# A change to a kernel

A Trainium2 kernel in Tile. Each change is traced through the code before it is run; then its result is given, and at the end why.

## The inputs

From the reference program:

~~~python
D_MODEL = 2048
BATCH = 1
SEQ = 512
DEPTH = 1
PLE_DIM = 256
A_HEADS = 16
A_KV_GROUPS = 4
A_REP = A_HEADS // A_KV_GROUPS
HEAD_DIM = 64
A_WIDTH = A_HEADS * HEAD_DIM
A_KV_WIDTH = A_KV_GROUPS * HEAD_DIM
CMP_LEN = 32
CMP_STRIDE = 16
CMP_RATIO = CMP_LEN // CMP_STRIDE
SEL_BLOCK = 64
SEL_TOP_N = 16
WINDOW = 512
Q_BLOCK = 128
FORCE_BONUS = 1000.0
B_WIDTH = D_MODEL // 2
B_GROUPS = 8
B_GROUP_DIM = B_WIDTH // B_GROUPS
B_CHUNK = 128
N_BRANCHES = 2
NEG = -1e30
EPS = 1e-6
IN_SPLITS = [A_WIDTH,
             6 * A_KV_WIDTH,
             3 * A_HEADS,
             A_WIDTH,
             2 * B_WIDTH,
             B_WIDTH,
             N_BRANCHES * D_MODEL]
IN_WIDTH = int(sum(IN_SPLITS))
SPLIT_IDX = [int(c) for c in np.cumsum(IN_SPLITS)[:-1]]
kernel_name = "hybrid_nsa_gmlp_gated_block"
_drawn_inputs = setup_inputs
def setup_inputs(seed: int = 0) -> dict:
    key = jax.random.key(seed)
    ks = jax.random.split(key, 24)
    f32 = jnp.float32
    nrm = lambda k, shape, sc: jax.random.normal(k, shape, f32) * sc
    L = DEPTH
    return {
        "x": nrm(ks[0], (BATCH, SEQ, D_MODEL), 1.0),
        "p": nrm(ks[1], (DEPTH, BATCH, SEQ, PLE_DIM), 1.0),
        "norm_g": 1.0 + nrm(ks[2], (L, D_MODEL), 0.05),
        "w_in": nrm(ks[3], (L, D_MODEL, IN_WIDTH), D_MODEL ** -0.5),
        "cmp_pe_k": nrm(ks[4], (L, CMP_LEN, HEAD_DIM), 0.1),
        "cmp_w1_k": nrm(ks[5], (L, CMP_LEN, HEAD_DIM, HEAD_DIM), (CMP_LEN * HEAD_DIM) ** -0.5),
        "cmp_w2_k": nrm(ks[6], (L, HEAD_DIM, HEAD_DIM), HEAD_DIM ** -0.5),
        "cmp_pe_v": nrm(ks[7], (L, CMP_LEN, HEAD_DIM), 0.1),
        "cmp_w1_v": nrm(ks[8], (L, CMP_LEN, HEAD_DIM, HEAD_DIM), (CMP_LEN * HEAD_DIM) ** -0.5),
        "cmp_w2_v": nrm(ks[9], (L, HEAD_DIM, HEAD_DIM), HEAD_DIM ** -0.5),
        "ln_v_g": 1.0 + nrm(ks[10], (L, B_WIDTH), 0.05),
        "ln_v_b": nrm(ks[11], (L, B_WIDTH), 0.02),
        "sgu_w": nrm(ks[12], (L, B_GROUPS, B_CHUNK, B_CHUNK), B_CHUNK ** -0.5),
        "sgu_b": 1.0 + nrm(ks[13], (L, B_GROUPS, B_CHUNK), 0.05),
        "w_up_a": nrm(ks[14], (L, A_WIDTH, D_MODEL), A_WIDTH ** -0.5),
        "w_up_b": nrm(ks[15], (L, B_WIDTH, D_MODEL), B_WIDTH ** -0.5),
        "w_out": nrm(ks[16], (L, D_MODEL, D_MODEL), D_MODEL ** -0.5),
        "w_ple": nrm(ks[17], (L, PLE_DIM, D_MODEL), PLE_DIM ** -0.5),
        "w_ple_gate": nrm(ks[18], (L, D_MODEL, D_MODEL), D_MODEL ** -0.5),
        "final_g": 1.0 + nrm(ks[19], (D_MODEL,), 0.05),
    }
def setup_inputs(seed=0):
    import zlib
    import numpy as np
    out = dict(_drawn_inputs(seed))
    spreads = {}
    factors = {'norm_g': 2.693,
     'cmp_pe_k': 8.0,
     'cmp_w1_k': 4.451,
     'cmp_w2_k': 4.421,
     'cmp_pe_v': 21.044,
     'ln_v_g': 8.0,
     'ln_v_b': 33.621,
     'sgu_b': 6.026}
    for name, (base, spread) in spreads.items():
        noise = np.random.default_rng([zlib.crc32(name.encode()), seed]).standard_normal(out[name].shape)
        drawn = base * np.exp(spread * noise) if base else spread * noise
        out[name] = __import__('jax').numpy.asarray(drawn.astype(out[name].dtype))
    for name, factor in factors.items():
        out[name] = (out[name] * factor).astype(out[name].dtype)
    return out
~~~

## The kernel

This version passes the check below. Parts that the changes do not touch are left out, as marked.

~~~python
import math
from collections import deque
from contextlib import ExitStack
from functools import partial
import numpy as np
import concourse.bass as bass
import concourse.tile as tile
from concourse import mybir
from concourse._compat import with_exitstack
from concourse.masks import make_identity
F32 = mybir.dt.float32
F32R = mybir.dt.float32r
# ... lines 13 to 17 left out
P = 128
S = 512
D = 2048
TT = S // P
# ... lines 22 to 24 left out
HD = 64
# ... lines 26 to 61 left out
def probe(nc, banks, w, f, ident):
    lo, up = slice(0, 64), slice(64, 128)
    rows = (lo, up)
# ... lines 65 to 67 left out
    def turns(n):
        for i in range(n):
            for b, h in zip((0, 1), rows):
                nc.tensor.transpose(banks[b][:, i * 64:i * 64 + 64], f[h, i * P:i * P + P], ident[h, h])
    def rows_64(n):
        for i in range(n):
            for b, h in zip((0, 1), rows):
# ... lines 75 to 84 left out
def kernel_body(ctx: ExitStack, tc: tile.TileContext, x, p, norm_g, w_in,
# ... lines 86 to 95 left out
    stream = ctx.enter_context(tc.tile_pool(name="stream", bufs=3))
# ... lines 97 to 146 left out
    def high(hi, src, scale=None):
# ... lines 148 to 151 left out
    def low(hi, lo, src, scale=None):
# ... lines 153 to 157 left out
    def split(hi, lo, src, scale=None, later=False):
# ... lines 159 to 167 left out
    last_sub, before, spots = [], [], {}
# ... lines 169 to 192 left out
    def add_job(job):
# ... lines 194 to 197 left out
        if job.kind == "S":
# ... lines 199 to 208 left out
            if job.reload:
                first = [("b11", 0), ("b12", 0)] + [(t, j) for j in range(1, half // 2) for t in ("b12", "b11")]
                for tag, j in first + [(t, j) for t in ("b22", "b11'", "b21") for j in range(half // 2)]:
# ... lines 212 to 237 left out
        first = 0
        while first < job.kt:
            n = min(job.per_load, job.kt - first)
            li = add_load("raw", weights(job, first, n, job.c0), n, job.cols)
            for k in range(first, first + n, job.per_sub):
                last_sub[li] = len(subs)
                subs.append((job, k, min(job.per_sub, first + n - k), (li, first)))
            first += n
    raw, parts = {}, {}
# ... lines 247 to 249 left out
    def load_to(i):
        while state["loads"] <= min(i, len(loads) - 1):
            tag, src, n, cols = loads[state["loads"]]
            if tag == "raw":
                t = stream.tile([P, n, cols], F32, tag="raw", name="raw")
# ... lines 255 to 319 left out
    def split_to(i, more=1, lows=True):
        while state["high"] < len(subs):
# ... lines 322 to 326 left out
            if job.kind == "S" and narrow(job, k):
                hi = [stream.tile([P, job.cols], F32R, tag="hi", name="hi", bufs=4) for _ in range(2)]
# ... lines 329 to 338 left out
            else:
                hi = stream.tile([P, n, job.cols], F32R, tag="hi", name="hi", bufs=4)
# ... lines 341 to 347 left out
        while state["low"] <= min(i, state["high"] - 1):
            job, k, n, ld = subs[state["low"]]
            pt = parts[state["low"]]
            if job.kind == "S" and narrow(job, k):
                pt[1] = [stream.tile([P, job.cols], F32R, tag="lo", name="lo") for _ in range(2)]
# ... lines 353 to 361 left out
            else:
                pt[1] = stream.tile([P, n, job.cols], F32R, tag="lo", name="lo")
# ... lines 364 to 380 left out
    def slow_one():
# ... lines 382 to 387 left out
    def pop():
        state["late"] += state["rate"]
        while state["late"] >= 1:
            state["late"] -= 1
            slow_one()
# ... lines 393 to 570 left out
    def parts_later(hi, lo, src, then=None, at=deferred):
        def second():
# ... lines 573 to 575 left out
        def first():
            high(hi, src)
            (lows_behind if at is behind else deferred).append(second)
        at.append(first)
    stores = {"6": [], "3": []}
    third = {}
    def h_chunk(c, temps, homes):
# ... lines 583 to 591 left out
        def put_7(src):
            o = [(stream if c == 3 else third["p"]).tile([P, 2, 256], F32R, tag=tag, name="h_" + tag, bufs=n if c == 3 else 1)
# ... lines 594 to 638 left out
    def turn_k(b, hf):
# ... lines 640 to 644 left out
        sl, rows = slice(256 * hf, 256 * hf + 256), (slice(0, 64), slice(64, 128))
        for a in range(2):
            for e in range(2):
                nc.scalar.copy(ob_h[rows[e], kk(b, 2 * a + e), sl], ps[rows[e], a * 256:a * 256 + 256])
        def lows():
            for a in range(2):
                for e in range(2):
                    g = kk(b, 2 * a + e)
                    nc.vector.tensor_tensor(out=ob_l[rows[e], g, sl], in0=ps[rows[e], a * 256:a * 256 + 256],
                                            in1=ob_h[rows[e], g, sl].bitcast(F32), op=ALU.subtract)
# ... lines 655 to 679 left out
    qs, held = {}, []
# ... lines 681 to 741 left out
    dram = ctx.enter_context(tc.tile_pool(name="dram", bufs=1, space=bass.MemoryType.DRAM))
# ... lines 743 to 780 left out
    u_dram, vn_dram, zb_dram = (dram.tile([S, 1024], F32, name=n) for n in ("u_d", "vn_d", "zb_d"))
    mix = {}
# ... lines 783 to 799 left out
    def evac_quad(final, place=None, tiles=True, then=None, negate=False):
        keep = {}
        def e(p, ps):
            if p in "156":
                tag, pool, bufs = {"1": ("s1", quad["pool"], 2), "5": ("hi", stream, 4), "6": ("lo", stream, 3)}[p]
# ... lines 805 to 835 left out
            else:
                for t in range(2):
# ... lines 838 to 840 left out
                    final(2 + t, 0, stream.tile([P, 512], F32, tag="hi", name="c21", bufs=4) if tiles else None, ps[t])
# ... lines 842 to 854 left out
    def final_u(t, c, o, src):
        nc.scalar.activation(o, src, AF.Gelu_apprx_tanh)
        later(lambda: nc.gpsimd.dma_start(u_dram[block(t, c)], o))
# ... lines 858 to 877 left out
    def final_zb(t, c, o, src):
        g = mix["pool"].tile([P, 512], F32, tag="v", name="g", bufs=2)
        nc.scalar.activation(g, src, AF.Tanh, scale=0.5)
        def rest():
            nc.vector.scalar_tensor_tensor(out=o, in0=g, scalar=1.0, in1=src, op0=ALU.add, op1=ALU.mult)
            nc.gpsimd.dma_start(zb_dram[block(t, c)], o)
# ... lines 884 to 942 left out
    def evac_out(p, ps):
        added = {"1": 0, "2": 0, "7": 2, "4": 2, "6": 2}.get(p)
        negated = {"1": 0, "7": 2, "5": 2, "3": 0}.get(p)
        for t in range(2 if negated is not None else 0):
            o = stream.tile([P, 512], F32, tag="hi", name="term", bufs=4)
# ... lines 948 to 999 left out
    def evac_wide(p, ps, cb):
        if p in "256":
            for t in range(2):
                tag, pool, n = ("s1", quad["pool"], 2) if p == "6" and cb else ("lo", stream, 3) if p == "6" else ("hi", stream, 4)
# ... lines 1004 to 1006 left out
        if p in "137":
# ... lines 1008 to 1010 left out
            if cb:
                background.extend([nothing] * (4 * (q == "a")) + finish_rows(q))
# ... lines 1013 to 1015 left out
    def finish_last(t, ps):
        x2, ple = (wide_rows(n)[:, t, :512] for n in ("xd", "pled"))
        sg = stream.tile([P, 512], F32, tag="hi", name="sg", bufs=4)
# ... lines 1019 to 1047 left out
    def end_row(ps):
        xd, ple = wide_rows("xd")[:, 0, 512:], wide_rows("pled")[:, 0, 512:]
        mean_to(2, 1)
        sg = stream.tile([P, 512], F32, tag="hi", name="sg", bufs=4)
# ... lines 1052 to 1056 left out
    def keep_half(ps):
        o = keeps["side"] = stream.tile([P, 512], F32, tag="lo", name="kept", bufs=3)
# ... lines 1059 to 1072 left out
    def last_halves(ps, cols):
        xc, xd = (wide_rows(n) for n in ("xc", "xd"))
        r2, r3 = rest[:, 2:3], rest[:, 3:4]
        sg = stream.tile([P, 512], F32, tag="hi", name="sg", bufs=4)[:, cols]
        if not cols.start:
            keeps["o"] = stream.tile([P, 512], F32, tag="lo", name="weighed", bufs=3)
# ... lines 1079 to 1105 left out
    with tc.tile_pool(name="xin", bufs=4, side="right") as xin:
# ... lines 1107 to 1196 left out
    def weight_sum(job, q, p, first, second):
# ... lines 1198 to 1203 left out
        return [lambda: nc.gpsimd.dma_start(o, of(first)),
                lambda: nc.gpsimd.dma_start(o, of(second), accum_op=ALU.add)]
    slow.extend(lambda r=slice(t * P, t * P + P): nc.gpsimd.dma_start(x2_dram[r, 512:1024], x[r, 512:1024]) for t in range(TT))
    summed = [j for j in jobs if j.sums]
    for group in (summed[0:2], summed[2:3], summed[3:4]):
        for p, first, second in (("5", "b12", "b11"), ("7", "b22", "b12"), ("6", "7", "b11"), ("4", "6", "b21")):
            chains = [weight_sum(job, q, p, first, second) for job in group for q in range(job.kt // 4)]
# ... lines 1211 to 1232 left out
    with tc.tile_pool(name="cmp", bufs=1) as cmp:
# ... lines 1234 to 1269 left out
        for n in range(2):
            src = b[:, n * NCMP:(n + 1) * NCMP].rearrange("p (s o e) -> p e o s", s=2, o=8)
            for e, rows in enumerate((slice(0, 64), slice(64, 128))):
                h, l = (tok[rows, :, n, i, 0, NCMP:] for i in range(2))
                high(h, src[rows, e])
                deferred.append(partial(low, h, l, src[rows, e]))
# ... lines 1276 to 1289 left out
        for n, (rows, other) in enumerate(sides):
            for m in range(8):
# ... lines 1292 to 1296 left out
                if m == 7:
                    nc.tensor.matmul(hid[n][:, :2 * width], wh, both, start=False, stop=True)
                    nc.scalar.copy(moved_b[rows], hid[n][other, :2 * width])
                    nc.scalar.copy(moved_a[rows], hid[n][rows, width:2 * width])
# ... lines 1301 to 1308 left out
        for n, (rows, _) in enumerate(sides):
            nc.vector.tensor_tensor(out=moved_a[rows], in0=hid[n][rows, :width], in1=moved_a[rows], op=ALU.add)
# ... lines 1311 to 1360 left out
    slots = []
# ... lines 1362 to 1434 left out
        lo = att.tile([P, S], F32R, tag="ptl", name="ptl", bufs=3)
        split(hi[:, :w], lo[:, :w], b[:, :w], later=True)
        moved[s, bi] = (hi, lo)
    def values(s, bi):
# ... lines 1439 to 1441 left out
        hi, lo = moved.pop((s, bi))
# ... lines 1443 to 1445 left out
        for e, (j, k) in enumerate(bl[bi]):
            w = vt[:, br[j], k, g]
            first = br[j] == 0 and bi == 0 and e == 0
            last = br[j] == 1 and bi == len(bl) - 1 and e == len(bl[bi]) - 1
            nc.tensor.matmul(o, w, hi[:, e * 256:e * 256 + 256], start=first, stop=False)
# ... lines 1451 to 1487 left out
    def cmp_parts(g):
        for r in range(4):
            rows, cols = slice(32 * r, 32 * r + 32), slice((r % 2) * HD, (r % 2) * HD + HD)
            h, l = (vcb[rows, j, cols] for j in (0, 1 + r // 2))
            nc.gpsimd.tensor_copy(h, vc[rows, g])
            nc.gpsimd.tensor_tensor(out=l, in0=vc[rows, g], in1=h.bitcast(F32), op=ALU.subtract)
# ... lines 1494 to 1597 left out
        for at, e in enumerate(events):
# ... lines 1599 to 1619 left out
    mix["pool"] = ph_mix.enter_context(tc.tile_pool(name="mix", bufs=1))
    tmp_pool.update(p=quad["pool"], n=3, tag="hs")
    load_next()
    wn, ws = ([mix["pool"].tile([P, 4, P], F32, tag=tags[i], name=n, bufs=2 if tags == "vv" else 1) for i in range(2)]
              for n, tags in (("wn", "vv"), ("ws", ("g0", "g1"))))
    tri = mix["pool"].tile([P, P], F32, tag="w", name="tri")
# ... lines 1626 to 1638 left out
    def put_steps(w, c, dst, scale, negated=False):
        def put(n, tags, places, sl=slice(0, 512)):
            def f():
                width = sl.stop - sl.start
                h = mix["pool"].tile([P, S], F32R, tag=tags[0], name="pt_" + tags[0], bufs=2 if tags[0] == "v" else 1)
                if len(tags) == 2:
                    l = mix["pool"].tile([P, S], F32R, tag=tags[1], name="pt_" + tags[1])
# ... lines 1646 to 1668 left out
    def oa_chunk(c):
        w = {}
        def load():
            for n, f in (("1", c), ("2", c + 4)):
                w[n] = mix["pool"].tile([P, S], F32, tag="v", name="oa_f", bufs=2)
                nc.gpsimd.dma_start(w[n], o32_dram[:, f])
        put, sums_13, sums_24 = put_steps(w, c, oa_dram, 0.5)
        return ([load] + 5 * [nothing] + [put("2", ("g0", "g1"), (5, 6))] + 3 * [nothing]
                + [put("1", ("g0",), (0,), lo_t), sums_13, sums_24, put("1", ("g1",), (2, 4)), nothing, put("2", ("g0",), (3, 1))])
    def nothing():
# ... lines 1679 to 1681 left out
    def merged_sums():
# ... lines 1683 to 1685 left out
        def parts(hi, lo, src, scale=None):
# ... lines 1687 to 1689 left out
            c = k // 2
            if c not in wholes:
                wholes[c] = ring(c, F32).rearrange("p h (a t) -> p h a t", a=2)
            nc.scalar.mul(wholes[c][:, :, k % 2], b.rearrange("p (h t) -> p h t", h=2), scale)
        def first(k, b, scale):
            o = wholes[(k - 8) // 2][:, 1, k % 2]
            deferred.append(lambda: nc.vector.scalar_tensor_tensor(out=o, in0=b[:, hi_t], scalar=scale, in1=o,
                                                                   op0=ALU.mult, op1=ALU.subtract))
        def third(c):
            _, _, a21, a11 = halves(c)
            thirds[c] = stream.tile([P, 2, 256], F32, tag="lo", name="third")
            sub(thirds[c], a11, a21)
        def second(c):
            _, _, s1, s2 = halves(c)
            add(s2, s2, s1)
        def fourth(c):
            _, k2, s4, s2 = halves(c)
            sub(s4, s2, act_h(k2, lo_t))
            sub(s4, s4, act_l(k2, lo_t))
        def parts_7(c):
            k1 = halves(c)[0]
            parts(act_h(k1, hi_t), act_l(k1, hi_t), thirds[c])
        def parts_of_sum(p, at, scale=None):
            def f(c):
                k1 = halves(c)[0]
                parts(sum_part(p, k1, lo_t), sum_part(p, k1, hi_t), halves(c)[at], scale)
            return f
        plan = [[] for _ in range(28)]
        for c in range(4):
            for f, piece in ((second, 9 + c),
                             (parts_of_sum("6", 3, -1.0), 10 + c), (parts_of_sum("5", 2), 14 + c), (fourth, 18 + c),
                             (parts_of_sum("3", 2), 20 + c)):
                plan[piece].append(partial(f, c))
        cs = (2, 3, 0, 1)
        sevens = [lambda n=n: [f(cs[n - i]) for i, f in ((1, parts_7), (0, third)) if 0 <= n - i < 4] for n in range(5)]
        return whole, first, sevens, [lambda fs=fs: [f() for f in fs] for fs in plan]
    def s4_chunk(c, new_sum=new_sum):
        k1, k2 = slice(2 * c, 2 * c + 2), slice(2 * c + 8, 2 * c + 10)
        w = {}
        def first():
            o = w["o"] = new_sum()
            sub(o, act_h(k2, lo_t), sum_part("6", k1, lo_t))
            sub(o, o, sum_part("6", k1, hi_t))
        def second():
            o = w["o"]
            add(o, o, act_l(k2, lo_t))
            parts_later(sum_part("3", k1, lo_t), sum_part("3", k1, hi_t), o)
        return [first, second]
    nc.gpsimd.memset(tri, 1.0)
    nc.gpsimd.affine_select(out=tri, in_=tri, pattern=[[1, P]], compare_op=ALU.is_ge, fill=0.0,
                            base=0, channel_multiplier=-1)
    state["pops"] = 1.33
    fill(20)
    b = bank("o", "ps_b")
    nc.tensor.transpose(b[:, :P], bn, ident)
    nc.vector.tensor_copy(sgu_bt, b[:, :8])
    fill(4)
    for hf in range(2):
        b = bank("o", "ps_w")
        for j in range(4):
            nc.tensor.transpose(b[:, j * P:j * P + P], wn[hf][:, j], ident)
        nc.vector.tensor_tensor(out=ws[hf], in0=b.rearrange("p (g t) -> p g t", g=4),
                                in1=tri.unsqueeze(1).to_broadcast([P, 4, P]), op=ALU.mult)
        nc.gpsimd.dma_start(ws_dram[:, 4 * hf:4 * hf + 4], ws[hf])
        fill(4)
    for c in range(4):
        background.extend(oa_chunk(c))
    finish("vn")
    state.update(rate=0.5, step=0)
    fill(4 * 22)
    state["rate"] = 0
    assert not background
    finish("zb")
    assert not background
    def aggregate():
        for t in range(TT):
            nc.vector.bn_aggr(mv[:, t], bst[:, t])
        nc.scalar.activation(sd, mv[:, :, 1], AF.Sqrt, bias=eps_t)
        nc.vector.reciprocal(sd, sd)
        nc.vector.scalar_tensor_tensor(out=shift, in0=mv[:, :, 0], scalar=-1.0, in1=sd, op0=ALU.mult, op1=ALU.mult)
# ... lines 1770 to 1777 stand in the diff
            nc.gpsimd.dma_start(w["w"], ws_dram[:, g])
            grab("v", vn_dram, "v", 2)
            w["n"] = mix["pool"].tile([P, 2, P], F32, tag="g1", name="mix_n")
# ... lines 1781 to 1788 stand in the diff
            nc.vector.tensor_tensor(out=w["l"], in0=w["v"], in1=w["h"].bitcast(F32), op=ALU.subtract)
        def normal():
            for t in range(TT):
                nc.scalar.activation(w["v"][:, t], w["v"][:, t], AF.Identity, scale=sd[:, t:t + 1], bias=shift[:, t:t + 1])
        def affine():
            w["p"] = stream.tile([P, 2, P], F32R, tag="hi", name="mix_p", bufs=4)
            nc.scalar.copy(w["p"][:, 0], w["w"])
            for i, op in enumerate((ALU.mult, ALU.add)):
                nc.vector.tensor_tensor(out=w["v"], in0=w["v"], in1=w["n"][:, i].unsqueeze(1).to_broadcast([P, TT, P]), op=op)
            nc.vector.tensor_tensor(out=w["p"][:, 1], in0=w["w"], in1=w["p"][:, 0].bitcast(F32), op=ALU.subtract)
        def spatial():
            b = bank(quad["spare"], "ps_sv")
            for n, (i, v) in enumerate(((0, "h"), (0, "l"), (1, "h"))):
                nc.tensor.matmul(b, w["p"][:, i], w[v].rearrange("p t c -> p (t c)"), start=n == 0, stop=n == 2)
            def gate():
                u, z = (w[n].rearrange("p t c -> p (t c)") for n in "uz")
                nc.vector.scalar_tensor_tensor(out=u, in0=b, scalar=sgu_bt[:, g:g + 1], in1=u, op0=ALU.add, op1=ALU.mult)
                nc.vector.tensor_tensor(out=u, in0=u, in1=z, op=ALU.mult)
            deferred.append(gate)
        def turn():
            b = bank(quad["spare"], "ps_ob")
            for t in range(TT):
                nc.tensor.transpose(b[:, t * P:t * P + P], w["u"][:, t], ident)
            def keep():
                if g < 4:
                    o = both["1"] = stream.tile([P, S], F32, tag="lo", name="ob_f", bufs=3)
                else:
                    o = both["2"] = mix["pool"].tile([P, S], F32, tag="v", name="ob_f", bufs=2)
                nc.scalar.mul(o, b, 0.5)
            deferred.append(keep)
        return [first, slow_one, nothing, slow_one, normal, nothing, affine, second,
                slow_one, nothing if g < 4 else slow_one, spatial, slow_one, nothing, turn]
    def group_pair(c):
        both = {}
        put, sums_13, sums_24 = put_steps(both, c, ob_dram, None, negated=True)
        def sums_put():
            sums_24()
            put("1", ("g0",), (2, 4))()
        return (group(c, both) + group(c + 4, both) + [nothing, put("2", ("g0", "g1"), (5, 6)), nothing, nothing,
                put("1", ("v",), (0,), lo_t), sums_13, sums_put, nothing, put("2", ("g1",), (3, 1)), nothing])
    background.append(aggregate)
    for c in range(4):
        background.extend(group_pair(c))
    state["pops"] = 1.42
    state["rate"] = 0
    for q in range(3):
        finish(f"m{q}")
    fill(4 * 8)
    def load_slot(slot, src, i, t):
        t = t.rearrange("p a s -> p (a s)").rearrange("p (h k s) -> p h k s", h=2, k=4)
        nc.gpsimd.dma_start(t, src[:, i])
        slot["1563724"[i]] = t
    load_oa, load_ob = partial(load_slot, oa_slot, oa_dram), partial(load_slot, ob_slot, ob_dram)
    for i in range(2):
        load_oa(i, ob_h[:, 4 * i:4 * i + 4])
    fill(4 * 8)
    for i in range(2):
        load_oa(2 + i, ob_l[:, 4 * i:4 * i + 4])
    for i in range(2):
        load_oa(4 + i, new_s4(i))
    finish("m3")
    assert not background and not slow
    ph_mix.close()
    xp = ctx.enter_context(tc.tile_pool(name="xp", bufs=1, side="right"))
    def new_x(dtype=F32):
        t = xp.tile([P, 4, S], dtype, tag="x", name="x")
        return t
    load_oa(6, new_x(F32R))
    load_gate_a(0)
    fill(4 * 4)
    load_gate_a(1)
    finish("ua0")
    assert not slow
    slow.extend(gate_slow)
    state.update(late=0, rate=0.4)
    def gates_a(cgs):
        background.extend(lambda cg=cg, t=t: gate_a(cg, t) for cg in cgs for t in range(TT))
    state["pops"] = 1
    gates_a((0, 1))
    load_gate_a(2)
    fill(4 * 4)
    for i in range(2):
        load_ob(i, ob_h[:, 4 * i:4 * i + 4])
    load_gate_a(3)
    fill(4 * 4)
    for i in range(2):
        load_ob(2 + i, ob_l[:, 4 * i:4 * i + 4])
    state["rate"] = 0
    fill(4 * 2)
    load_ob(4, new_s4(0))
    finish("ua1")
    assert not background
    load_ob(5, new_s4(1))
    gates_a((2, 3))
    fill(4)
    load_ob(6, new_x(F32R))
    fill(6)
    load_gate_b(1)
    fill(8)
    load_gate_b(0)
    def turn_merged(i, banks, fills, each):
        fills = list(fills)
        for cg in (2 * i + 1, 2 * i):
            src, scale = parts_of["h"][cg], -0.5 if cg % 2 else 0.5
            if cg % 2:
                dest = [new_part(q, cg - j) for j, q in enumerate("ll")]
            for j in (0, 2):
                pair = [bank(banks[2 - cg % 2 * 2 + j // 2], "ps_m") for e in range(2)]
                for e, b in enumerate(pair):
                    for t in range(TT):
                        c = (j + e) * P
                        nc.tensor.transpose(b[:, t * P:t * P + P], src[:, t, c:c + P], ident)
                k = 4 * cg + j
                if cg % 2:
# ... lines 1903 to 1924 left out
    whole, first, sevens, plan = merged_sums()
# ... lines 1926 to 1932 left out
    def load_x(cg, t, src=x):
# ... lines 1934 to 1957 left out
    def third_sum(c):
        a = whole[0, c]
        o = stream.tile([P, 2, 256], F32, tag="lo", name="third", bufs=3)
# ... lines 1961 to 1964 left out
        hi, lo = (stream.tile([P, 2, 256], F32R, tag=tag, name="third", bufs=n) for tag, n in (("hi", 4), ("lo", 3)))
# ... lines 1966 to 1980 left out
        a = whole[0, c]
        o = a[:, :, hi_t]
        nc.vector.scalar_tensor_tensor(out=o, in0=o, scalar=-1.0, in1=a[:, :, lo_t], op0=ALU.mult, op1=ALU.subtract)
        parts_at("6", c, o)
    def sum_3(c):
        o = whole[0, c][:, :, hi_t]
        nc.vector.scalar_tensor_tensor(out=o, in0=o, scalar=-1.0, in1=whole[1, c][:, :, lo_t], op0=ALU.mult, op1=ALU.subtract)
        parts_at("3", c, o)
    def tasks(f, *cs):
        background.extend(partial(f, c) for c in cs)
    load_x(0, new_x())
    background.extend(plan)
    fill(4)
    turn_merged(1, "oggg", (4, 12, 7, 1), first)
    finish("wo0")
    assert not background
    fill(8)
    state.update(pops=1, between=True)
    turn_x2(0, "gg", (4, 4))
    load_x(1, new_x(), x2_dram)
    tasks(third_sum, 0, 1)
    fill(4 * 5)
    turn_x2(1, "gg", (4, 4))
    load_x(2, new_x())
    homes["5", 0], homes["6", 0] = ob_h[:, 0:4], ob_h[:, 4:8]
    for f in (sum_5, sum_6):
        tasks(f, 0, 1)
    fill(4 * 6)
    load_x(3, new_s4(1, F32))
    homes["3", 0] = new_s4(0)
    homes["2", 0], homes["4", 0] = ob_l[:, 0:4], ob_l[:, 4:8]
    for f in (sum_3, other_parts):
        tasks(f, 0, 1)
    fill(4 * 4)
    homes["1", 0], homes["1", 1] = new_part("h", 0), new_part("l", 0)
    tasks(first_parts, 0, 1)
    fill(4 * 2)
    assert not background
    store_x2(2)
    turn_x2(2, "gg", (4, 4))
    tasks(first_parts, 2, 3)
    finish("wo2")
    def load_rows(q, tag, t):
        top, half = quads[q]
        row_tiles[tag + q] = t
        for i in range(2):
            r, c = slice((2 * top + i) * P, (2 * top + i) * P + P), slice(1024 * half, 1024 * half + 1024)
            nc.gpsimd.dma_start(wide_rows(tag + q)[:, i], (x2_dram if tag == "x" else spill)[r, c])
    def last_quarter():
        store_x2(3)
        def each(j, pair):
            for i, b in enumerate(pair):
                for p, t in (("2", lo_t), ("4", hi_t)):
                    v = home(p, 1)
                    split(v[:, 0, j + i], v[:, 1, j + i], b[:, t], later=True)
        turn_x2(3, "os", (4, 4), each)
    def tail_parts(pair):
        pg.tails.extend((ob_h[:, 2 * j:2 * j + 2], ring(j, F32R)) for j in pair)
        ld = subs[-1][3]
        background.extend(lambda j=j: parts_later(*pg.tails[j], raw[ld["b12", 2 * j + 1]]) for j in pair)
    def open_spot(tag, *tiles):
        for t in tiles:
            spots.setdefault(tag, deque()).extend(t[:, i:i + 2] for i in range(0, t.shape[1], 2))
        load_next()
    def at_unit(n):
        if n == 0:
            open_spot("x", new_x())
        if n == 2:
            homes["2", 1], homes["4", 1] = place("h1", F32R), place("l1", F32R)
            homes["5", 1], homes["6", 1] = place("h2", F32R), place("l2", F32R)
            homes["3", 1], homes["7", 1] = place("h3", F32R), place("l3", F32R)
            last_quarter()
            return 2
        if n == 5:
            open_spot("x", new_s4(1, F32))
            for f in (third_sum, sum_5, sum_6, sum_3):
                tasks(f, 2, 3)
            homes["7", 0] = ob_l[:, 0:4]
            for i in range(2):
                nc.gpsimd.dma_start(home("7", 0)[:, i], s3x_dram[:, i, 0:4])
# ... lines 2061 to 2070 stand in the diff
            load_rows("a", "ple", place("l0", F32))
        if n == 24:
            fg = f_tiles["fg"] = place("h1", F32).rearrange("p a s -> p (a s)")
            nc.gpsimd.dma_start(fg, bass.AP(tensor=final_g.tensor, offset=final_g.offset, ap=[[0, P], [1, D]]))
        if n == 26:
            row_tiles["sgb"] = place("h2", F32)
        if n in (28, 30):
            weigh_rows("a", n // 2 % 2)
        if n == 31:
            load_rows("b", "ple", place("l0", F32))
        if n in (32, 35, 41, 44):
            tail_parts(((n - 30) // 4,))
        if n in (32, 34):
            open_spot("c", ring(2 + n // 34, F32))
        if n == 36:
            load_rows("b", "x", new_s4(0, F32))
        if n == 38:
            open_spot("c", ob_h[:, 4:8].bitcast(F32))
        if n == 41:
            load_rows("c", "x", place("h3", F32))
        if n == 43:
            load_rows("c", "ple", place("l2", F32))
        if n == 45:
            load_rows("d", "x", place("l0", F32))
            row_tiles["sgc"] = place("h2", F32)
        if n == 48:
            load_rows("d", "ple", place("l3", F32))
            put_row(0, 1)
        if n == 49:
            put_row(0, 0)
        if n == 51:
            put_row(1, 0)
            background.append(partial(put_row, 1, 1))
        return 1
    n = 0
    while n < 52:
        step = at_unit(n)
        fill(4 if step == 1 else 0)
        n += step
    background.extend([nothing, partial(weigh_rows, "d", 0, slice(512)), partial(weigh_rows, "d", 1, slice(512)), nothing, squares_c[0], nothing, partial(weigh_rows, "c", 0)])
    finish("pg")
    probe(nc, [bank(b, "ps_z") for b in "ot"], ob_h, f_tiles["fg"], ident)
    ph_q.close()
    ph_r.close()
_INS = ["x", "p", "norm_g", "w_in", "cmp_pe_k", "cmp_w1_k", "cmp_w2_k", "cmp_pe_v", "cmp_w1_v", "cmp_w2_v",
        "ln_v_g", "ln_v_b", "sgu_w", "sgu_b", "w_up_a", "w_up_b", "w_out", "w_ple", "w_ple_gate", "final_g"]
_OUTS = [((1, 512, 2048), "float32")]
def kernel(**inputs):
    import concourse.bacc as _bacc
    from concourse.bass_utils import run_bass_kernel_spmd as _run
    nc = _bacc.Bacc("TRN2", target_bir_lowering=False, num_devices=1)
    arrays, args = {}, []
    for name in _INS:
        a = np.ascontiguousarray(inputs[name])
        arrays[f"in_{name}_dram"] = a
        args.append(nc.dram_tensor(f"in_{name}_dram", a.shape, mybir.dt.from_np(a.dtype), kind="ExternalInput").ap())
    for i, (shape, dtype) in enumerate(_OUTS):
        dt = mybir.dt.from_np(np.dtype(dtype))
        args.append(nc.dram_tensor(f"out_{i}_dram", shape, dt, kind="ExternalOutput").ap())
    with tile.TileContext(nc) as tc:
        kernel_body(tc, *args)
    r = _run(nc, [arrays], core_ids=[0])
    return r.results[0]["out_0_dram"]
~~~

## The check

Each version is built for the chip and then run in the instruction-level simulator with its race detector on. The run must end, and the outputs must be finite and agree with the reference within bounds. A version can fail by a data race, a semaphore race, a deadlock, NaN or inf, wrong values, a read of memory that it has not written, or a refusal by the build. The simulator fills memory that was never written with NaN and refuses most reads of bytes that still belong to an earlier tile. Tile gives a tile its slot at its first write; tiles of one tag take their slots in the order in which the code first writes them, while other ready work may be reordered; a deadlock over slots is found when the kernel is built.

## Change 1, to the kernel above

~~~diff
--- before.py
+++ after.py
@@ -1770,8 +1770,8 @@
     def group(g, both):
         w = {}
         cols = slice(g * P, g * P + P)
-        def grab(name, src, tag, bufs):
-            w[name] = mix["pool"].tile([P, TT, P], F32, tag=tag, name="mix_" + name, bufs=bufs)
+        def grab(name, src, tag, bufs, pool=None):
+            w[name] = (pool or mix["pool"]).tile([P, TT, P], F32, tag=tag, name="mix_" + name, bufs=bufs)
             nc.gpsimd.dma_start(w[name], src[:, cols].rearrange("(t p) c -> p t c", p=P))
         def first():
             w["w"] = mix["pool"].tile([P, P], F32, tag="w", name="mix_w")
@@ -1781,8 +1781,8 @@
             for i, src in enumerate((ln_g, ln_b)):
                 nc.gpsimd.dma_start(w["n"][:, i], bass.AP(tensor=src.tensor, offset=src.offset + g * P, ap=[[0, P], [1, P]]))
             grab("u", u_dram, "g0", 1)
+            grab("z", zb_dram, "lo", 3, stream)
         def second():
-            grab("z", zb_dram, "g1", 1)
             w["h"] = mix["pool"].tile([P, TT, P], F32R, tag="v", name="mix_h", bufs=2)
             nc.scalar.copy(w["h"], w["v"])
             w["l"] = stream.tile([P, TT, P], F32R, tag="hi", name="mix_l", bufs=4)
@@ -2061,10 +2061,10 @@
         if n == 8:
             open_spot("T", place("h0", F32))
         if n == 11:
-            load_rows("a", "x", new_x())
             open_spot("T", new_s4(1, F32))
         if n == 14:
             assert not background
+            load_rows("a", "x", new_x())
             open_spot("a", *(ring(i, F32) for i in range(4)))
             row_tiles["sga"] = place("h1", F32)
         if n == 16:
~~~

### Trace

1. Hunks in order.
   - `grab` gains `pool=None`; its default still resolves to `mix["pool"]`.
   - In `first`, the load of `z` (P×4×128 F32, 2048 bytes a partition) now comes from `stream`, tag `lo`, 3 bufs.
   - In `second`, the old `z` load into tag `g1` of `mix` goes away, so `z` is first written six list entries earlier.
   - In `at_unit`, `load_rows("a", "x", new_x())` moves from n == 11 to n == 14, after the assert; it touches tag `x` of `xp` (1 buf) and `x2_dram`.

2. Legality. `grab("z", zb_dram, "lo", 3, stream)` passes five arguments in the right order. The target is SBUF, and the DMA goes from DRAM F32 to F32, with no cast. `gate` reads `w["z"]` on VectorE through `for n in "uz"`; the name is written in `first`, well before. `zb_dram` is filled by `final_zb`'s `rest`; `finish("zb")` precedes the group list. Tile sees the DRAM tile's write and read. This closes.

3. Tag `g1` after the removal. `mix_n` takes `g1` in `first` and is last read in `affine`; `put("2", ("g0", "g1"), ...)` takes it next. With `z` gone, one tenant fewer shares the single buffer. No reader of the old `g1` bytes remains under the name `z`. Closed.

4. Tag `lo`: who holds its three slots during the m jobs? Printed tenants:
   - the low parts of the weight pieces that reach the last `else`, `pt[1] = stream.tile([P, n, job.cols], F32R, tag="lo", name="lo")`, needed by the matmuls (the branches before it are left out);
   - `ob_f` for g < 4, `both["1"] = stream.tile([P, S], F32, tag="lo", ...)`;
   - the kept product 6, `"6": ("lo", stream, 3)` in `evac_quad`;
   - now `z`.
   A 2 KiB tile fits a slot of that tag, so count rather than size is the question.

5. Lifetimes in pops. A group list has 14 entries: `first` is 0, `spatial` is 10 and `turn` is 13. A pair is 14 + 14 + 10 = 38 entries: after the two groups come nothing, put 2, nothing, nothing, put 1, `sums_13`, `sums_put`, nothing, put 2 and nothing. `ob_f` of group c is written by the deferred `keep` just after entry 13. Its readers are the put and sums steps over `both`, from entry 32. Thus it is live across the whole of group c+4. That group's `z` is live from entry 14 until the `gate` deferred at entry 24. From entry 14 to 24, two of three slots are held by the background.

6. Where does product 6 fall? `state["pops"] = 1.42`; `plan = [[] for _ in range(28)]` and the repeated `fill(4)` suggest 28 steps per job, four per product. Then 38 / 1.42 = 26.8 steps, which matches one pair per m job; four pairs plus `aggregate` are 153 entries against 4 × 28 × 1.42 = 159. Product 6 shares steps 8 to 15 with product 3 and is evacuated at about step 14. Entries 14 to 24 (15 to 25 with `aggregate`) are steps 10.5 to 17.6. The kept 6 arrives in that window.

7. First pair by hand. Around step 10, `ob_f` takes slot A. At about step 10.5, `z` of group 4 takes slot B. Slot C alone is left. At about step 14 the evacuation of product 6 takes C. The next low piece, for product 3 or 7, then has no slot. A has to wait for entry 32, B for `gate`, and C for a later product's evacuation. All three lie behind TensorE work: `gate` needs the `spatial` matmuls, issued at about step 17, after the matmuls of steps 13 to 16.

8. Could lookahead save it? `split_to(i, more=1, ...)` may write a low piece or two before the kept 6, which would move the block by a step or two at most. The block still stands before `spatial`. Without the change, A, the kept 6 and one rotating piece are exactly three, which works. For group c alone, `z` ends at entry 10, before `ob_f` exists, so that half is clear.

9. Left-out lines: the evacuation bound to the m jobs and the release point of the kept 6 are not printed. `quad["spare"]` in the group code fits `evac_quad`, but does not prove it.

10. The late `load_rows("a", "x", ...)`: the printed reader `weigh_rows("a", ...)` runs at n = 28 and 30, after n = 14. `new_x` reuses tag `x` after the n = 0 spots, and a later request waits less. `x2_dram` rows of quad a are stored earlier. `open_spot("T", ...)` draws on `new_s4`, another tile. No read ahead of the load shows.

11. Weighing. The `lo` ring in the second half of a pair has four long demands on three slots, with a cycle through TensorE order. Tile finds such a cycle when the kernel is built. The forecast is a slot deadlock; its uncertainty is the unprinted m evacuation.

Verdict before the run: it deadlocks (chance of passing: 27 in 100).

### Result

The version deadlocked.

~~~text
DeadlockException: Deadlock detected!
Tile raw_7749 (needed by I-7750, InstDMACopy from kernel.py::265) is waiting for a slot of tag 'raw' (without tag= or offset=, a tile's tag is its name) of pool 'stream' (bufs=3); all of that tag's slots are held by raw_7515, raw_7568, raw_7609.
Tile keep6_7650 (needed by I-7652, InstTensorCopy from kernel.py::807) is waiting for a slot of tag 'lo' of pool 'stream' (bufs=3); all of that tag's slots are held by keep6_7649, mix_z_7547, ob_f_7561.
If the tiles on a line above must be live at the same time, raise bufs= for their tag or give some of them another tag.
  line 2130, in kernel: with tile.TileContext(nc) as tc:
~~~

## Why change 1 failed

Another version passed the same check. Against the failing version:

~~~diff
--- before.py
+++ after.py
@@ -1770,19 +1770,20 @@
     def group(g, both):
         w = {}
         cols = slice(g * P, g * P + P)
-        def grab(name, src, tag, bufs, pool=None):
-            w[name] = (pool or mix["pool"]).tile([P, TT, P], F32, tag=tag, name="mix_" + name, bufs=bufs)
+        def grab(name, src, tag, bufs):
+            w[name] = mix["pool"].tile([P, TT, P], F32, tag=tag, name="mix_" + name, bufs=bufs)
             nc.gpsimd.dma_start(w[name], src[:, cols].rearrange("(t p) c -> p t c", p=P))
         def first():
             w["w"] = mix["pool"].tile([P, P], F32, tag="w", name="mix_w")
             nc.gpsimd.dma_start(w["w"], ws_dram[:, g])
             grab("v", vn_dram, "v", 2)
+            grab("u", u_dram, "g0", 1)
+        def rows():
             w["n"] = mix["pool"].tile([P, 2, P], F32, tag="g1", name="mix_n")
             for i, src in enumerate((ln_g, ln_b)):
                 nc.gpsimd.dma_start(w["n"][:, i], bass.AP(tensor=src.tensor, offset=src.offset + g * P, ap=[[0, P], [1, P]]))
-            grab("u", u_dram, "g0", 1)
-            grab("z", zb_dram, "lo", 3, stream)
         def second():
+            grab("z", zb_dram, "g1", 1)
             w["h"] = mix["pool"].tile([P, TT, P], F32R, tag="v", name="mix_h", bufs=2)
             nc.scalar.copy(w["h"], w["v"])
             w["l"] = stream.tile([P, TT, P], F32R, tag="hi", name="mix_l", bufs=4)
@@ -1816,7 +1817,7 @@
                     o = both["2"] = mix["pool"].tile([P, S], F32, tag="v", name="ob_f", bufs=2)
                 nc.scalar.mul(o, b, 0.5)
             deferred.append(keep)
-        return [first, slow_one, nothing, slow_one, normal, nothing, affine, second,
+        return [first, slow_one, rows, slow_one, normal, nothing, affine, second,
                 slow_one, nothing if g < 4 else slow_one, spatial, slow_one, nothing, turn]
     def group_pair(c):
         both = {}
~~~

The change moves `z` into a ring whose three slots are already spoken for. `grab("z", zb_dram, "lo", 3, stream)` gives it tag `lo` from `first` until the deferred `gate` reads it.

The same ring serves `ob_f` (`both["1"] = stream.tile([P, S], F32, tag="lo", name="ob_f", bufs=3)`), live from `keep` until the last `put("1", ...)`, and product 6. `evac_quad` maps "6" to `("lo", stream, 3)`, and the message shows two such tiles, keep6_7649 and keep6_7650. That makes 1 + 1 + 2 = 4 tiles for 3 slots.

At the stop keep6_7649, mix_z_7547 and ob_f_7561 hold all three, so the copy I-7652 cannot start. Likely the matmuls of `spatial`, which `gate` awaits, stand behind the work that this copy blocks; the releases of keep6_7649 and ob_f_7561 are also later. The stuck `raw` tile is likely a consequence.

The rule, that a tile waits for a slot of its tag until a holder is released, comes from the text of the check and the message. The repair's `grab("z", zb_dram, "g1", 1)` in `second` cures it: one `ob_f` and two kept tiles fill three slots. The original kernel was protected by the same line.

On a chip. The build stops while the instructions are being ordered, so no program exists and nothing reaches a chip.

The trace in hindsight. The forecast was right; steps 4 to 7 decided it, by finding `z`, `ob_f` and the kept 6 together in `lo`.

Step 7: "The next low piece, for product 3 or 7, then has no slot" names the wrong tile; the message shows the second kept tile, keep6_7650, waiting. It also says "A has to wait for entry 32"; `sums_put`, at entry 34, still reads `"1"`.

Step 8: "A, the kept 6 and one rotating piece are exactly three" is false; the kept 6 takes two, so 1 + 2 fills the ring.

Step 1: "six list entries earlier" is false; `first` is entry 0 and `second` is entry 7, so `z` moves seven entries.

Step 3: `put("2", ("g0", "g1"), ...)` "takes it next" is false for group c; `mix_n` of group c+4 does, at entry 14.

Step 6's product order and step 10's "stored earlier" rested on left-out lines. The passing version keeps the later `load_rows`, settling step 10's doubt in the simulator.

To carry over. When a long-lived tile is moved to another pool's tag, list every tile of that tag live in the window, counting how many tiles each evacuation keeps at once, and compare the sum with `bufs`. Then check whether a holder's release depends on the work that would wait.
